# A change to a kernel

A Trainium2 kernel in Tile. Each change is traced through the code before it is run; then its result is given, and at the end why.

## The inputs

From the reference program:

~~~python
D_MODEL = 1024
BATCH = 1
SEQ = 1024
DEPTH = 2
GRID_W = 64
CTX_LEN = 256
N_MIXERS = 3
EPS = 1e-6
F32 = jnp.float32
M_EXPAND = 2
M_DI = M_EXPAND * D_MODEL
M_HEADDIM = 64
M_NH = M_DI // M_HEADDIM
M_NG = 8
M_HPG = M_NH // M_NG
M_NS = 128
M_CONV_W = 5
M_CHUNK = 128
M_CONV_CH = M_DI + 2 * M_NG * M_NS
M_IN = M_DI + M_CONV_CH + 2 * M_NH
A_HEADDIM = 64
A_NH = D_MODEL // A_HEADDIM
A_NKV = 4
A_REP = A_NH // A_NKV
A_W = A_NH * A_HEADDIM
A_KW = A_NKV * A_HEADDIM
A_IN = 2 * A_W + 2 * A_KW
A_QBLOCK = 128
ROPE_BASE = 10000.0
S_DI = D_MODEL
S_GROUP = 16
S_NG = S_DI // S_GROUP
S_P = 64
N_A = (DEPTH + N_MIXERS - 1) // N_MIXERS
N_B = (DEPTH + N_MIXERS - 2) // N_MIXERS
N_C = DEPTH // N_MIXERS
kernel_name = 'hybrid_ssd_gqa_s5_diffusion_trunk'
~~~

The reference program's inputs, by name, type and shape:

~~~text
x: float32 [1, 1024, 1024]
c: float32 [1, 1024]
ctx: float32 [1, 256, 1024]
c_ctx: float32 [1024]
norm_w: float32 [2, 1024]
mod_w: float32 [2, 1024, 3072]
mod_b: float32 [2, 3072]
final_norm_w: float32 [1024]
m_in_w: float32 [1, 1024, 6208]
m_conv_w: float32 [1, 5, 4096]
m_conv_b: float32 [1, 4096]
m_a_log: float32 [1, 2, 32]
m_dt_bias: float32 [1, 2, 32]
m_d: float32 [1, 32]
m_norm_w: float32 [1, 2048]
m_out_w: float32 [1, 2048, 1024]
a_in_w: float32 [1, 1024, 2560]
a_q_norm: float32 [1, 64]
a_k_norm: float32 [1, 64]
a_out_w: float32 [1, 1024, 1024]
s_in_w: float32 [0, 1024, 2048]
s_lambda_re: float32 [0, 2, 64, 64]
s_lambda_im: float32 [0, 2, 64, 64]
s_log_step: float32 [0, 2, 64]
s_b_re: float32 [0, 2, 64, 64, 16]
s_b_im: float32 [0, 2, 64, 64, 16]
s_c_re: float32 [0, 2, 64, 16, 64]
s_c_im: float32 [0, 2, 64, 16, 64]
s_d: float32 [0, 1024]
s_glu_w: float32 [0, 1024, 1024]
s_glu_b: float32 [0, 1024]
s_out_w: float32 [0, 1024, 1024]
~~~

## The kernel

This version passes the check below. Parts that the changes do not touch are left out, as marked.

~~~python
import heapq
from contextlib import ExitStack
from types import SimpleNamespace
import concourse.bass as bass
import concourse.tile as tile
from concourse import mybir
FT = mybir.dt.float32
FR = mybir.dt.float32r
I32 = mybir.dt.int32
AF = mybir.ActivationFunctionType
OP = mybir.AluOpType
AX = mybir.AxisListType
PSUM = bass.MemoryType.PSUM
DRAM = bass.MemoryType.DRAM
D = 1024
NT = 10
TOK = 128 * NT
KT = D // 128
EPS = 1e-6
NEVER = -1e30
NG = 8
UW = TOK + 6
CW = TOK + 2
BLOCKS = ((0, 2), (2, 6), (6, 10))
NBLK = ((0, 256), (256, 768), (768, 1280))
SUM_POOL = (0, 1, 2, 3, 5, 6, 8)
WE = 4
SC_ACT, LO_POOL = (1, 4, 7), (0, 3, 6)
ORDER = [("c", 0, q) for q in range(4)] + [("z", 0, 0)]
for g_ in range(1, 8):
    ORDER += [("c", g_, 0), ("c", g_, 1), ("z", 0, 0)] + [("z", 0, 0)] * (g_ in (2, 4, 6)) + [("c", g_, 2), ("c", g_, 3)]
ORDER += [("z", 0, 0)] * 5
NCH, NLAB = 6, 3
# ... lines 34 to 40 stand in the diff
    def __init__(self, rings):
        self.free, self.ops, self.turns, self.given = dict(rings), [], {}, {}
    def hold(self, ring):
        self.turns[ring] = self.turns.get(ring, 0) + 1
        return SimpleNamespace(ring=ring, users=0, n=self.turns[ring])
    def count(self, ring):
        return self.turns[ring] - 1
    def turn(self, name):
        self.turns[name] = self.turns.get(name, 0) + 1
        return self.turns[name] % 2
    def op(self, eng, f, after=(), rank=0., us=.38, takes=(), uses=(), table=None, move=MOVE, small=False):
        takes = [(h, sum(x.ring == h.ring for x in takes[:i])) for i, h in enumerate(takes)]
        holds = list({id(h): h for h in (*(h for h, _ in takes), *uses)}.values())
        o = SimpleNamespace(eng=eng, f=f, after=[a for a in after if a], rank=rank, us=us, takes=takes, holds=holds,
                            table=table, end=None, n=len(self.ops), move=.05 if small else move)
        for h in holds:
            h.users += 1
        self.ops.append(o)
        return o
    def order(self):
        todo = {}
        for o in self.ops:
            todo.setdefault(o.eng, []).append(o)
        for q in todo.values():
            q.sort(key=lambda o: (o.rank, o.n))
        busy, table, moved, now, started, events = {e: 0. for e in todo}, {}, 0., 0., [], [0.]
        ends = []
        while any(todo.values()):
            now = heapq.heappop(events)
            while ends and ends[0][0] <= now + 1e-9:
                for h in heapq.heappop(ends)[2].holds:
                    h.users -= 1
                    if not h.users:
                        self.free[h.ring] += 1
            for e, q in todo.items():
# ... lines 76 to 78 left out
                for o in q:
                    if best and o.rank > best[0]:
                        break
                    if any(a.end is None or a.end + (0. if a.eng == e else LINK) > now + 1e-9 for a in o.after):
                        continue
                    if any(self.free[h.ring] <= i or h.ring not in ANY and h.n != self.given.get(h.ring, 0) + i + 1
                           for h, i in o.takes):
                        continue
                    r = o.rank + (SWITCH[e][0] if o.table and o.table != table.get(e) else 0.)
# ... lines 88 to 93 left out
                for h, _ in o.takes:
                    self.free[h.ring] -= 1
                    self.given[h.ring] = h.n
                us = o.us
                if o.table and o.table != table.get(e):
                    table[e], us = o.table, us + SWITCH[e][1]
                busy[e] = now + us
                o.end = busy[e]
                if e == "SP":
                    moved = max(moved, o.end) + o.move
                    o.end = moved + LAND
                started.append(o)
# ... lines 106 to 111 left out
def rows(ap, parts):
    return bass.AP(tensor=ap.tensor, offset=ap.offset, ap=[[0, parts]] + [list(d) for d in ap.ap])
def flat(ap):
    return ap.rearrange("p a b -> p (a b)")
def emit(tc, A, out):
    nc = tc.nc
    V, S, G, T, Q = nc.vector, nc.scalar, nc.gpsimd, nc.tensor, nc.sync
    left, right = ExitStack(), ExitStack()
    P0 = left.enter_context(tc.tile_pool(name="p0", bufs=1))
    DR = left.enter_context(tc.tile_pool(name="dr", bufs=1, space=DRAM))
    BIG = right.enter_context(tc.tile_pool(name="big", bufs=1, side="right"))
    def scratch(name, shape):
        return DR.tile(shape, FT, name=name)
    la_d = scratch("la_d", [NT, 64, 128])
    e_d = scratch("e_d", [64, TOK])
    y_d = scratch("y_d", [16, 128, TOK])
    z_d = scratch("z_d", [16, 128, TOK])
    h1_d = scratch("h1_d", [8, 128, D])
    q_d = DR.tile([2, 16, 64, 1024], FT, name="q_d")
    sg_d = scratch("sg_d", [8, 128, 1024])
    m_d = scratch("m_d", [2, 4096])
    def mm3(o, lh, ll, rh, rl, first, last):
        T.matmul(o, lh, rh, start=first, stop=False)
        T.matmul(o, lh, rl, start=False, stop=False)
        T.matmul(o, ll, rh, start=False, stop=last)
    class Ring:
# ... lines 138 to 140 left out
            return self.pool.tile([128, 512], FT, tag="wraw", bufs=self.raw, name="wraw")
        def split(self, w):
            hi = self.pool.tile([128, 512], FR, tag="whi", bufs=self.parts, name="whi")
            lo = self.pool.tile([128, 512], FR, tag="wlo", bufs=self.parts, name="wlo")
# ... lines 145 to 148 left out
        def load(self, src, w=None):
            w = self.raw_tile() if w is None else w
            Q.dma_start(w, src)
            return self.split(w)
    ones = P0.tile([128, 128], FT, name="ones")
    G.memset(ones, 1.0)
    ident = P0.tile([128, 128], FT, name="ident")
    G.affine_select(ident, ones, [[1, 128]], OP.is_equal, 0.0, base=0, channel_multiplier=-1)
    mhalf = P0.tile([128, 1], FT, name="mhalf")
# ... lines 158 to 164 left out
    mnw = P0.tile([128, 16], FT, name="mnw")
    gcol = [P0.tile([128, KT, 2], FT, name=f"gcol{i}") for i in range(2)]
    shcol = [P0.tile([128, KT, 2], FT, name=f"shcol{i}") for i in range(2)]
# ... lines 168 to 170 left out
    def rsq(pool, ssq, width, tag, bufs=3):
        n = ssq.shape[-1]
        r = pool.tile([128, n], FT, tag=tag, bufs=bufs, name="rsq")
        V.tensor_scalar(r, ssq, 1.0 / width, EPS, op0=OP.mult, op1=OP.add)
        G.tensor_tensor(r, r, mhalf.to_broadcast([128, n]), op=OP.pow)
        return r
    def mod_cols(i, shift, scale):
        V.tensor_copy(shcol[i], shift)
        V.scalar_tensor_tensor(gcol[i], scale, 1.0, normw[:, i, :, None].to_broadcast([128, KT, 2]),
                               op0=OP.add, op1=OP.mult)
    def both_parts():
        return [BIG.tile([128, KT, TOK], FR, tag=n, name=n) for n in ("inh", "inl")]
    WR = Ring(BIG, 2, 4)
# ... lines 184 to 186 left out
    def psum(tag, shape):
        return PS.tile(shape, FT, tag=tag, bufs=PSN[tag], name=tag)
# ... lines 189 to 203 left out
    plan = Plan({"piece": 20, "xt": 4, "raw": 4, "wraw": 2, "mraw": 2, "wparts": 4, "pj": 2, "ub": 2, "ch": NCH, "zs": 2, "tc": 2,
                 "st": 1, "yd": 1, "yo": 1, "xst": 1, "Bt": 1, "PV": 1, "xw": 3, "tm": 1, "lab": NLAB, "W0": 2, "W1": 2, "es": 3})
# ... lines 206 to 216 left out
    def small(rank, dst, src):
        return plan.op("SP", lambda: Q.dma_start(dst, src), [], rank, small=True)
    def sums():
        hold = [plan.hold(n) for n in ("st", "yo", "yd")]
        t, last = {}, None
        bias = P0.tile([128, 2, 16], FT, name="modbc")
        b = small(-990, bias, A["mod_bc"])
        for i in range(32):
            ch, kt = divmod(i, KT)
            hp = plan.hold("piece")
            def bring(i=i, ch=ch, kt=kt):
                if i == 0:
                    X["spare"] = BIG.tile([128, KT * TOK], FT, tag="inh", name="spare")
                w = X["spare"][:, (i % 20) * 512:(i % 20 + 1) * 512]
                Q.dma_start(w, A["mod_w"][0, kt * 128:(kt + 1) * 128, ch * 512:(ch + 1) * 512])
            def product(i=i, ch=ch, kt=kt):
                if i == 0:
                    t["p"] = [psum(n, [128, 4, 2]) for n in ("st", "yo", "yd", "yd")]
                w = X["spare"][:, (i % 20) * 512:(i % 20 + 1) * 512]
                for c in range(4):
                    T.matmul(t["p"][c][:, ch], w[:, c * 128:(c + 1) * 128], cc[:, kt], start=(kt == 0), stop=(kt == KT - 1))
            a = plan.op("SP", bring, first, -900 + i, takes=[hp])
            last = plan.op("PE", product, [a, last], -900 + i, .9, takes=hold if i == 0 else [], uses=hold + [hp])
# ... lines 240 to 248 left out
    def normalised(t, rank):
        hold, x = plan.hold("ch" if t < NCH else "xt"), {}
        js = plan.hold("junk")
        def bring():
            x["t"] = CH.tile([128, CW], FT, tag="ch", name="xt")[:, 0:D] if t < NCH else \
                pool["now"].tile([128, D], FT, tag="xt", bufs=4, name="xt")
            Q.dma_start(x["t"], A["ctx"][t * 128:(t + 1) * 128, :] if t < 2 else A["x"][(t - 2) * 128:(t - 1) * 128, :])
        def square():
            x["s"] = pool["now"].tile([128, 1], FT, tag="ssq", bufs=4, name="ssq")
            S.activation(pool["now"].tile([128, D], FT, tag="junk", bufs=1, name="junk"), x["t"], AF.Square, accum_out=x["s"])
        def mean():
            x["r"] = pool["now"].tile([128, 1], FT, tag="rs", bufs=4, name="rsq")
            V.tensor_scalar(x["r"], x["s"], 1.0 / D, EPS, op0=OP.mult, op1=OP.add)
# ... lines 262 to 264 left out
        a = plan.op("POOL", lambda: G.tensor_tensor(x["r"], x["r"], mhalf, op=OP.pow), [a], rank, .55)
        a = plan.op("DVE", lambda: V.tensor_scalar(x["t"], x["t"], x["r"], None, op0=OP.mult), [a], rank, 1.0, uses=[hold])
        return x, hold, a
    def modulated(b, xs, cols, rank):
        lo, hi = NBLK[b]
        n, j = hi - lo, int(lo == 0)
        for kt in range(KT):
            bank, raw, t = plan.hold("tc"), plan.hold("raw"), {}
            def turn(kt=kt, t=t):
                t["p"] = psum("tc", [128, 512])
                for i, x in enumerate(xs):
                    T.transpose(t["p"][:, i * 128:(i + 1) * 128], x[0]["t"][:, kt * 128:(kt + 1) * 128], ident)
            def modulate(kt=kt, t=t):
                x = t["x"] = pool["now"].tile([128, 512], FT, tag="raw", bufs=4, name="raw")[:, :n]
                if kt in SC_ACT:
                    S.activation(x, t["p"][:, :n], AF.Identity, bias=shcol[0][:, kt, j:j + 1], scale=gcol[0][:, kt, j:j + 1])
                else:
                    V.tensor_scalar(x, t["p"][:, :n], gcol[0][:, kt, j:j + 1], shcol[0][:, kt, j:j + 1], op0=OP.mult, op1=OP.add)
            def high(kt=kt, t=t):
                S.activation(X["inh"][:, kt, lo:hi], t["x"], AF.Copy)
            def low(kt=kt, t=t):
                (G if kt in LO_POOL else V).tensor_tensor(X["inl"][:, kt, lo:hi], t["x"], X["inh"][:, kt, lo:hi].bitcast(FT),
                                                          op=OP.subtract)
# ... lines 288 to 302 left out
        [(dskip[j * 64:(j + 1) * 64], bass.AP(tensor=A["m_d"].tensor, offset=A["m_d"].offset + j, ap=[[0, 64], [2, 16]]))
         for j in range(2)])]
    second = [plan.op("-", change("su2", reuse_waits="tile"), list(ready_in.values()), us=0.)]
# ... lines 306 to 315 left out
        raw, parts = plan.hold("wraw"), [plan.hold("wparts") for _ in range(2)]
        t = {}
        def bring():
            t["w"] = WR.raw_tile()
            Q.dma_start(t["w"], A["w_dt"])
        def halves(i):
            return t["w"][:, i * 256:(i + 1) * 256].rearrange("p (a b) -> p a b", a=4)
        def high(i):
            t[i] = BIG.tile([128, 4, 2, 64], FR, tag="whi", bufs=4, name="wd")
            S.activation(t[i][:, :, 0], halves(i), AF.Copy)
        def low(i):
            V.tensor_tensor(t[i][:, :, 1], halves(i), t[i][:, :, 0].bitcast(FT), op=OP.subtract)
        a = plan.op("SP", bring, [], DT_RANK - 40, takes=[raw])
        ws = []
# ... lines 330 to 332 left out
        done = []
        for b, (lo, hi) in enumerate(NBLK):
# ... lines 335 to 361 left out
            def turn(c0=c0, c1=c1, t=t):
                t["p"] = psum("tc", [128, 8, 2, 32])
                for c in range(c0, c1):
                    T.transpose(flat(t["p"][:, c - c0]), Y["dv"][:, c * 128:(c + 1) * 128], ident[0:64, 0:64])
            def keep(c0=c0, c1=c1, t=t):
                if not c0:
                    tab("v")
                V.tensor_copy(Y["v"][:, :, c0:c1, :].rearrange("p d c h -> p c d h"), t["p"][:, :c1 - c0])
# ... lines 370 to 401 left out
        tr = step("POOL", tri, [], .6)
# ... lines 403 to 410 left out
            def keep(d=d, t=t):
                if not d:
                    tab("la")
                V.tensor_copy(Y["la"][:, d], t["p"])
# ... lines 415 to 419 left out
            def total(d=d, t=t):
                t["p"] = psum("tc", [128, NT, 32])
                T.matmul(t["p"], ones, Y["dA"][:, d], start=True, stop=True)
# ... lines 423 to 433 left out
        a = step("DVE", lambda: V.tensor_tensor(te_t, te_t, Y["lnd"], op=OP.add), te + [ln], .82)
        te = step("ACT", lambda: S.activation(te_t, te_t, AF.Exp), [a], .76, table="exp")
        u = step("DVE", lambda: V.tensor_tensor(u_t, Y["lnd"], Y["la"], op=OP.subtract), las + [ln], .82)
        lac = step("DVE", lambda: V.tensor_copy(tab("lac", [128, NT, 2, 32]).rearrange("p c d h -> p d c h"), Y["la"]), las, .5)
# ... lines 438 to 440 left out
            def turn(c0=c0, c1=c1, t=t):
                t["p"] = psum("tc", [64, 4, 128])
                for c in range(c0, c1):
                    T.transpose(t["p"][:, c - c0, :], Y["lac"][:, c].rearrange("p d h -> p (d h)"), ident)
            def keep(c0=c0, c1=c1, t=t):
                if not c0:
                    tab("laT", [64, NT, 128])
                V.tensor_copy(Y["laT"][:, c0:c1], t["p"][:, :c1 - c0])
# ... lines 449 to 459 left out
    third = [plan.op("-", change("sp", reuse_waits="tile"), [la_op, e_op, te_op, u_op] + dec_ops, us=0.)]
    def load(src, after=(), rank=0., raws="wraw"):
        raw, parts, t = plan.hold(raws), plan.hold("wparts"), {}
        odd = plan.turn("wlo")
        def bring():
            t["w"] = WR.raw_tile()
            Q.dma_start(t["w"], src)
        def high():
            t["hi"] = BIG.tile([128, 512], FR, tag="whi", bufs=4, name="whi")
            t["lo"] = BIG.tile([128, 512], FR, tag="wlo", bufs=4, name="wlo")
            S.activation(t["hi"], t["w"], AF.Copy)
        def low():
            (G if odd else V).tensor_tensor(t["lo"], t["w"], t["hi"].bitcast(FT), op=OP.subtract)
# ... lines 473 to 479 left out
        for b, (lo, hi) in enumerate(NBLK):
# ... lines 481 to 495 left out
        for lo, hi, pt, bank, mm in project(16 + ct, rank):
# ... lines 497 to 513 left out
        for lo, hi, pt, bank, mm in project(zt, rank):
# ... lines 515 to 520 left out
    def mix(g, chs, rank):
        (x0, hx0, ax0), (x1, hx1, ax1), (bt, hb, ab), (ct, hc, ac) = chs
        xs, hx = (x0, x1), (hx0, hx1)
        h4 = slice(4 * g, 4 * g + 4)
        seq = [0.]
        def op(eng, f, after, us, **kw):
            seq[0] += .01
            return plan.op(eng, f, after, rank + seq[0], us, **kw)
# ... lines 529 to 531 left out
        order = (0, 1, 9, 2, 8, 3, 7, 4, 6, 5)
        def trans(n, c):
            t0, bank, t = tok0(c), plan.hold("tc"), {}
            def turn():
# ... lines 536 to 552 left out
        def state(i):
            bank, t, mms = plan.hold("st"), {}, []
            for d, c in ((0, i), (1, BORD[i])):
                hw = plan.hold("xw")
                def scale(d=d, c=c):
                    t[d] = pool["now"].tile([128, 4, 64], FT, tag="xw", bufs=3, name="xw")
                    G.tensor_tensor(t[d], s["xst"][:, c], te_t[:, d, c, h4][:, :, None].to_broadcast([128, 4, 64]), op=OP.mult)
                def product(d=d, c=c):
                    if d == 0:
                        t["st"] = psum("st", [128, 2, 4, 64])
                    T.matmul(flat(t["st"][:, d]), s["Bt"][:, c, :], flat(t[d]), start=True, stop=True)
                a = op("POOL", scale, [ready[c][0], te_op], .80, takes=[hw], uses=[hxst])
                mms.append(op("PE", product, [a, ready[c][1]] + mms, .44, takes=[bank] if d == 0 else [], uses=[bank, hw, hBt]))
            if i == 0:
                def keep():
                    s["PV"] = pool["now"].tile([128, 9, 2, 4, 64], FT, tag="PV", name="PV")
                    S.activation(s["PV"][:, 0], t["st"], AF.Copy)
# ... lines 570 to 577 left out
                pv[0] = op("DVE", lambda: V.tensor_tensor(s["PV"][:, i], t["tm"], t["st"], op=OP.add), [a] + mms, .68,
                           uses=[ht, hPV, bank])
        def wmat(c):
            t0, t, ws, bank = tok0(c), {}, [], plan.hold("tc")
            for d in range(2):
                hl, hw = plan.hold("lab"), plan.hold(f"W{d}")
                sgn = 1 - 2 * d
                def bring(d=d):
                    t["l", d] = pool["now"].tile([128, 4, 128], FT, tag="lab", bufs=NLAB, name="lab")
                    src = bass.AP(tensor=la_d.tensor, offset=la_d.offset + (c * 64 + d * 32 + g * 4) * 128,
                                  ap=[[0, 128], [1, 512]])
                    Q.dma_start(flat(t["l", d]), src)
# ... lines 590 to 605 left out
            a = op("DVE", lambda: V.tensor_tensor(t["w", 0], t["w", 0], t["w", 1], op=OP.add), [w[1] for w in ws], .75,
                   uses=[w[0] for w in ws])
            a = op("DVE", lambda: V.tensor_tensor(t["w", 0], t["w", 0], t["cb"][:, None, :].to_broadcast([128, 4, 128]),
                                                  op=OP.mult), [a, b], .68, uses=[ws[0][0], bank])
# ... lines 610 to 625 left out
        def inner(bi):
# ... lines 627 to 630 left out
            for q in range(2):
                def add(q=q):
# ... lines 633 to 636 left out
        def y_out(bi, q):
# ... lines 638 to 641 left out
            for d in range(2):
                he, hy = plan.hold("es"), plan.hold("yo")
# ... lines 644 to 646 left out
                def bring(d=d):
                    t["e", d] = pool["now"].tile([128, 512], FT, tag="es", bufs=3, name="es")
                    for j in range(2):
                        src = bass.AP(tensor=e_d.tensor, offset=e_d.offset + (d * 32 + 4 * g + 2 * q + j) * TOK + c0 * 128,
                                      ap=[[0, 64], [1, n]])
                        Q.dma_start(t["e", d][j * 64:(j + 1) * 64, :n], src)
# ... lines 653 to 662 left out
                last = g == NG - 1 and bi == 2
                eng, E, us = ("DVE", V, .75) if last else ("POOL", G, 1.5)
                if bi == 0:
                    eng, E, us = "DVE", V, .30
                def add(d=d, E=E, lo=lo, hi=hi):
# ... lines 668 to 694 left out
    done = [None]
    def mod_later(n, q, rank):
        i, ch = LATER[n]
        both = range(1 + (n < 6))
        for kt in (2 * q, 2 * q + 1):
            raw, t = plan.hold("mraw"), {}
            def bring(kt=kt, t=t):
                t["w"] = pool["now"].tile([128, 512], FT, tag="mraw", bufs=2, name="mraw")
                Q.dma_start(t["w"], A["mod_w"][i, kt * 128:(kt + 1) * 128, ch * 512:(ch + 1) * 512])
            def add(j, kt=kt, t=t):
                if kt == 0:
                    V.tensor_scalar(macc[j], t["w"], cc[:, kt, j:j + 1], None, op0=OP.mult)
                else:
                    V.scalar_tensor_tensor(macc[j], t["w"], cc[:, kt, j:j + 1], macc[j], op0=OP.mult, op1=OP.add)
            a = plan.op("SP", bring, third, rank - 20, takes=[raw])
            for j in both:
                done[0] = plan.op("DVE", lambda j=j, f=add: f(j), [a, done[0]], rank, .92, uses=[raw])
# ... lines 712 to 714 left out
        def bias():
            t["r"] = pool["now"].tile([128, 512], FT, tag="mraw", bufs=2, name="mr")
            Q.dma_start(t["r"][0:1], A["mod_b"][i:i + 1, ch * 512:(ch + 1) * 512])
        b = plan.op("SP", bias, third, rank, takes=[hr], small=True)
        last = []
        for j in both:
            hp, bank, w = plan.hold("wparts"), plan.hold("tc"), {}
            k = 32 * (j + 1)
            def plus(j=j):
                V.tensor_tensor(macc[j][0:1], macc[j][0:1], t["r"][0:1], op=OP.add)
            def high(j=j, w=w):
                w["hi"] = BIG.tile([128, 512], FR, tag="whi", bufs=4, name="whi")
                w["lo"] = BIG.tile([128, 512], FR, tag="wlo", bufs=4, name="wlo")
                S.activation(w["hi"], macc[j], AF.Copy)
            def low(j=j, w=w):
                V.tensor_tensor(w["lo"], macc[j], w["hi"].bitcast(FT), op=OP.subtract)
            def total(w=w):
                w["p"] = psum("tc", [128, 512])
                T.matmul(w["p"], onesr, w["hi"], start=True, stop=False)
                T.matmul(w["p"], onesr, w["lo"], start=False, stop=True)
            def keep(k=k, w=w):
                S.activation(t["r"][k:k + 1], w["p"][k:k + 1], AF.Copy)
            def store(j=j, k=k):
                Q.dma_start(m_d[j:j + 1, n * 512:(n + 1) * 512], t["r"][k:k + 1])
            a = plan.op("DVE", plus, [b, done[0]], rank, .70, uses=[hr])
            a = plan.op("ACT", high, [a], rank, .627, takes=[hp])
            a = plan.op("DVE", low, [a], rank, .80, uses=[hp])
            last.append(a)
            a = plan.op("PE", total, [a], rank, .47, takes=[bank], uses=[hp])
            a = plan.op("ACT", keep, [a], rank, .59, uses=[bank, hr])
            plan.op("SP", store, [a], rank, uses=[hr])
        done[0] = last[-1]
    chs, rank, zts = {}, 0., iter(range(16))
    for kind, g, q in ORDER:
        rank += 10
        if kind == "z":
            z_tile(next(zts), rank)
            continue
        chs.setdefault(g, []).append(conv_tile((2 * g, 2 * g + 1, 16 + g, 24 + g)[q], rank))
        mod_later(g, q, rank + LATE)
        if q == 3:
            mix(g, chs[g], rank + 1)
    with tc.manual_schedule():
        for f in plan.order():
            f()
    begun.pop().close()
    ssd.close()
    ssd_ps.close()
    p2, p2_ps = ExitStack(), ExitStack()
    PS = p2_ps.enter_context(tc.tile_pool(name="ps2", bufs=1, space=PSUM, reuse_waits="tile"))
    M2 = p2.enter_context(tc.tile_pool(name="m2", bufs=1, reuse_waits="tile"))
    work = [M2.tile([128, 5, 1024], FT, tag=n, name=f"work{n}") for n in ("kh", "kl")]
    work.append(M2.tile([128, 3, 1024], FT, tag="vv", name="workvv"))
    def psum(tag, shape):
        return PS.tile(shape, FT, tag=tag, bufs={"ob": 6, "tr": 2}[tag], name=tag)
    with ExitStack() as st:
# ... lines 771 to 790 stand in the diff
            V.scalar_tensor_tensor(h1, h1, rstd, xt, op0=OP.mult, op1=OP.add)
            if t >= 2:
                Q.dma_start(h1_d[t - 2], h1)
            ssq = M2.tile([128, 1], FT, tag="ssq", bufs=3, name="ssq")
            S.activation(xt, h1, AF.Square, accum_out=ssq)
# ... lines 796 to 879 stand in the diff
        def gate_weights(m):
            return [R3.load(A["wg"][m, :, h * 512:(h + 1) * 512]) for h in range(2)]
        wg = {m: gate_weights(m) for m in range(2)}
        rope = S3.tile([128, 8, 2, 64], FT, name="rope")
        Q.dma_start(rope, A["rope"])
        qkn = S3.tile([128, 2, 64], FT, name="qkn")
        Q.dma_start(qkn[:, 0], rows(A["q_norm"], 128))
        Q.dma_start(qkn[:, 1], rows(A["k_norm"], 128))
        V.tensor_scalar(qkn[:, 0], qkn[:, 0], 0.125, None, op0=OP.mult)
        tabs = []
        for i in range(2):
            tb = S3.tile([128, 8, 2, 64], FT, name="tabq") if i == 0 else rope
            wv = qkn[:, i].rearrange("p (a b d) -> p a b d", a=2, b=2)
            G.tensor_tensor(tb[:, :, 0], rope[:, :, 0], qkn[:, i][:, None, :].to_broadcast([128, 8, 64]), op=OP.mult)
            for b in range(2):
                for a in range(2):
                    o = a * 32 + b * 16
                    G.tensor_tensor(tb[:, :, 1, o:o + 16], rope[:, :, 1, o:o + 16],
                                    wv[:, a, 1 - b][:, None, :].to_broadcast([128, 8, 16]), op=OP.mult)
            tabs.append(tb)
        def chunk(ring, src):
            ps = [ring.load(src[:, i * 512:(i + 1) * 512]) for i in range(4)]
            return lambda kt: tuple(w[:, (kt % 2) * 256:(kt % 2 + 1) * 256] for w in ps[kt // 2])
        def project_tile(w, t):
            p = psum("ob", [128, 256])
            for kt in range(KT):
                wh, wl = w(kt)
                k = slice(t * 128, (t + 1) * 128)
                mm3(p, inh[:, kt, k], inl[:, kt, k], wh, wl, kt == 0, kt == KT - 1)
            return p
        def heads(p, t, which):
            sq = S3.tile([128, 4, 64], FT, tag="sr", bufs=3, name="sq")
            S.activation(sq.rearrange("p a b -> p (a b)"), p, AF.Square)
            ss = S3.tile([128, 4], FT, tag="ss", bufs=2, name="ss")
            V.tensor_reduce(ss, sq, AX.X, OP.add)
            r = rsq(S3, ss, 64, "rh")
            xn = S3.tile([128, 4, 64], FT, tag="xn", bufs=3, name="xn")
            V.tensor_tensor(xn, p.rearrange("p (a b) -> p a b", a=4), r[:, :, None].to_broadcast([128, 4, 64]),
                            op=OP.mult)
            xd = S3.tile([128, 4, 64], FT, tag="xd", bufs=5, name="xd")
            if t < 2:
                V.tensor_tensor(xd, xn, qkn[:, which][:, None, :].to_broadcast([128, 4, 64]), op=OP.mult)
            else:
                tb = tabs[which][:, t - 2]
                rot = S3.tile([128, 4, 64], FT, tag="sr", bufs=3, name="rot")
                x5 = xn.rearrange("p h (a b d) -> p h a b d", a=2, b=2)
                r5 = rot.rearrange("p h (a b d) -> p h a b d", a=2, b=2)
                s4 = tb[:, 1].rearrange("p (a b d) -> p a b d", a=2, b=2)
                for b in range(2):
                    G.tensor_tensor(r5[:, :, :, b], x5[:, :, :, 1 - b],
                                    s4[:, :, b][:, None].to_broadcast([128, 4, 2, 16]), op=OP.mult)
                V.tensor_tensor(xn, xn, tb[:, 0][:, None, :].to_broadcast([128, 4, 64]), op=OP.mult)
                V.tensor_tensor(xd, xn, rot, op=OP.add)
            return xd
        def turned(xd):
            pt = psum("tr", [128, 2, 128])
            for h in range(2):
                T.transpose(pt[:, h, :], flat(xd[:, 2 * h:2 * h + 2]), ident)
            return pt
        def lagged(first, second, tiles, lag=3):
            held = []
            for t in tiles:
                held.append((t, first(t)))
# ... lines 943 to 946 left out
        def gates():
            blocks = NBLK[1:]
            order = [(0, 0), (1, 0), (0, 1), (1, 1)] + [(m, b) for m in range(2, 8) for b in range(2)]
            for m, b in order:
# ... lines 951 to 953 left out
                p = psum("ob", [128, 512])
                for kt in range(KT):
# ... lines 956 to 973 left out
        def get_q(w, j, every):
            def get(t):
# ... lines 976 to 984 left out
        for _ in after:
# ... lines 986 to 999 left out
        def put_k(t, xd):
# ... lines 1001 to 1003 left out
            own = [[d[a * 64:(a + 1) * 64, a] for a in range(2)] for d in hs]
# ... lines 1005 to 1031 left out
        def max_tiles(u):
            return M2.tile([128, 2, 4, 3], FT, tag="mx", bufs=2, name="mx"), \
                nms[u % 2], M2.tile([8, 128], FR, tag="mt", bufs=2, name="mt")
# ... lines 1035 to 1060 left out
        def get_with(j, steps):
            get = get_q(chunk(WR, A["wq"][j]), j, int(j < 3))
# ... lines 1063 to 1071 left out
        for _ in fill:
# ... lines 1073 to 1075 left out
    right = ExitStack()
    WO = right.enter_context(tc.tile_pool(name="wo", bufs=1, side="right", reuse_waits="tile"))
    early = [WO.tile([128, WE, D], FR, name=n) for n in ("woh", "wol")]
    with ExitStack() as st:
        PS = st.enter_context(tc.tile_pool(name="ps4", bufs=1, space=PSUM, reuse_waits="tile"))
        S4 = st.enter_context(tc.tile_pool(name="s4", bufs=1, reuse_waits="tile"))
        def psum(tag, shape):
            return PS.tile(shape, FT, tag=tag, bufs={"sc": 3, "ot": 1, "dn": 1}[tag], name=tag)
        def pair():
            return psum("sc", [128, 2, 512])
        NP, NU = 6, len(units)
        plan = Plan({"q": 3, "sc": 3, "ot": 1, "dn": 1, "P": NP, "accP": 1, "accV": 1, "mx": 2, "rb": 2, "sg": 2, "ob": 2, "wr": 4})
        qs3.append([S4.tile([128, 512], FR, name=f"q2{i}") for i in range(3)])
        at = [S4.tile([128, 8, 512], FT, name=f"at{i}") for i in range(2)]
# ... lines 1090 to 1092 left out
        held, shifts, brought, finished, last_scores, turns = {}, {}, {}, {}, [], []
# ... lines 1094 to 1096 left out
        def queries(u):
# ... lines 1098 to 1103 left out
            brought[u] = plan.op("SP", lambda: load_queries(u, qs3[u % 3]), [setup] if u == 2 else [], 100 * u - 390, .8, takes=[held[u]],
                                 move=1.8)
        def maxima(u):
            x, q, R = qs3[u % 3], held[u], 100 * u - 130
            hm, t, rs = plan.hold("mx"), {}, []
# ... lines 1109 to 1122 left out
            def turn():
                t["p"] = psum("dn", [128, 512])[0:64, 0:128]
                T.transpose(t["p"], t["m"][1], ident)
# ... lines 1126 to 1128 left out
        def unit(u):
            b, p = units[u]
            kv, R, t = p // 2, 100 * u, {}
# ... lines 1132 to 1140 left out
                E, (k0, e0, h0), (kt, e1, h1), two = G if e == "POOL" else V, tiles[0], tiles[-1], len(tiles) == 2
                def add():
                    if two:
                        t[e] = S4.tile([128, 1024], FT, tag="acc" + e, bufs=1, name="acc")
# ... lines 1145 to 1181 left out
            a = plan.op("DVE", lambda: V.tensor_tensor(t["DVE"], t["DVE"], t["POOL"], op=OP.add), [t["aPOOL"], t["aDVE"]], R + 110, 1.3,
                        uses=list(ha.values()))
# ... lines 1184 to 1191 left out
            def keep():
                t["r"] = S4.tile([128, 512], FT, tag="rb", bufs=2, name="rb")
                S.activation(t["r"], t["d"], AF.Copy)
# ... lines 1195 to 1197 left out
            a = plan.op("POOL", lambda: G.tensor_tensor(t["r"], t["r"], t["g"], op=OP.mult), [a, g], R + 90, 1.4, uses=[hb, hg])
            finished[u] = plan.op("DVE", lambda: V.tensor_tensor(at[b][:, p], t["b"], t["r"], op=OP.mult), [a, ev], R + 90, .66,
                                  uses=[hb, he])
# ... lines 1201 to 1209 left out
        wparts, X4 = {}, {}
# ... lines 1211 to 1214 left out
        for kt in range(KT):
# ... lines 1216 to 1219 left out
                def bring(kt=kt, c=c, t=t):
                    t["w"] = WO.tile([128, 512], FT, tag="wr", bufs=4, name="wr")
                    Q.dma_start(t["w"], A["a_out_w"][kt * 128:(kt + 1) * 128, c])
# ... lines 1223 to 1233 left out
            def bring():
                tabs[i] = S4.tile([128, 1024], FT, tag="acc" + ("POOL", "DVE")[i], bufs=1, name="tab")
                Q.dma_start(tabs[i], rows(src, 128))
# ... lines 1237 to 1244 left out
            def high():
                x["h"] = p_tile(FR).rearrange("p (k t) -> p k t", k=KT)
                S.activation(x["h"], src, AF.Copy)
            def low():
                x["l"] = p_tile(FR).rearrange("p (k t) -> p k t", k=KT)
                V.tensor_tensor(x["l"], src, x["h"].bitcast(FT), op=OP.subtract)
# ... lines 1251 to 1264 left out
            def bring():
                for h in range(2):
                    x["1", h] = S4.tile([128, 512], FT, tag="sg", bufs=2, name="h1")
                    Q.dma_start(x["1", h], h1_d[t, :, h * 512:(h + 1) * 512])
# ... lines 1269 to 1279 left out
                def square(h=h):
                    S.activation(x["1", h], x["o", h], AF.Square, accum_out=x["s"][:, h:h + 1])
# ... lines 1282 to 1285 left out
            a = plan.op("DVE", lambda: V.tensor_tensor(x["s"][:, 0:1], x["s"][:, 0:1], x["s"][:, 1:2], op=OP.add), sq, R, .3)
            def mean():
                x["r"] = S4.tile([128, 1], FT, tag="rs", bufs=3, name="rsq")
                V.tensor_scalar(x["r"], x["s"][:, 0:1], 1.0 / D, EPS, op0=OP.mult, op1=OP.add)
            a = plan.op("DVE", mean, [a], R, .15)
            a = plan.op("POOL", lambda: G.tensor_tensor(x["r"], x["r"], mhalf, op=OP.pow), [a], R, .5)
            for h in range(2):
                c2 = slice(h * 512, (h + 1) * 512)
                e = plan.op("DVE", lambda h=h, c2=c2: V.scalar_tensor_tensor(x["o", h], x["o", h], x["r"], tabs[1][:, c2], op0=OP.mult,
                                                                            op1=OP.mult), [a, in_tabs[1]], R, .66, uses=[ho[h]])
# ... lines 1296 to 1346 left out
    arrays, A = {}, {}
# ... lines 1348 to 1355 left out
~~~

## The check

Each version is built for the chip and then run in the instruction-level simulator with its race detector on. The run must end, and the outputs must be finite and agree with the reference within bounds. A version can fail by a data race, a semaphore race, a deadlock, NaN or inf, wrong values, a read of memory that it has not written, or a refusal by the build. The simulator fills memory that was never written with NaN and refuses most reads of bytes that still belong to an earlier tile. Tile gives a tile its slot at its first write; tiles of one tag take their slots in the order in which the code first writes them, while other ready work may be reordered; a deadlock over slots is found when the kernel is built. The race detector takes semaphore waits and drains, with what follows from them, as order. Queue order serves between TensorE's matmuls and transposes, except in the row-tile case below; on another engine it does not order a compute instruction's write after an earlier compute instruction's read, whatever the distance. It also counts as data races, when nothing orders them, two engines on one PSUM bank and 32-partition quadrant, reads included; two matmuls from different row tiles of one tiling mode into one bank and quadrant; and two Pool instructions in which different Q7 cores both read or both write the same 16 partitions, the cores being counted from each operand's start partition. A wait on an engine's compute instruction covers its earlier compute instructions. Most reads of SBUF or PSUM bytes last written under another tensor's name are refused, padding included.

## Change 1, to the kernel above

~~~diff
--- before.py
+++ after.py
@@ -34,7 +34,7 @@
 URGENT, LATE, DT_RANK = 30., 40., 15.
 SWITCH = {"ACT": (8., 1.28), "PE": (15., .2)}
 LINK, MOVE, LAND = .5, .9, 2.6
-ANY = ("tc", "wparts", "pj", "sc", "dn")
+ANY = ("tc", "wparts", "pj", "sc", "dn", "tr")
 BORD = (1, 0, 9, 8, 7, 6, 5, 4, 3, 2)
 STEP_B = {c: i for i, c in enumerate(BORD)}
 class Plan:
@@ -771,20 +771,101 @@
         S2 = st.enter_context(tc.tile_pool(name="s2", bufs=1, reuse_waits="tile"))
         gts = [M2.tile([128, 1024], FT, tag=f"g{j}", name=f"gts{j}") for j in range(2)]
         raw6 = [work[2][:, i // 2, i % 2 * 512:(i % 2 + 1) * 512] for i in range(6)]
-        turn = [-1]
-        def piece():
-            turn[0] += 1
-            return raw6[turn[0] % 6]
         rt1 = work[1][0:4, 4]
         inh, inl = both_parts()
         R2 = Ring(S2, 1, 4)
-        def drain_tile(t, po):
-            h1 = work[0][:, t % 5]
-            g = gts[1 if t < 2 else 0]
-            V.tensor_tensor(h1[:, 0:512], po[0], g[:, 0:512], op=OP.mult)
-            S.activation(h1[:, 512:], po[1], AF.Copy)
-            G.tensor_tensor(h1[:, 512:], h1[:, 512:], g[:, 512:], op=OP.mult)
-            return h1
+        rings = {n + str(i): 1 for n, k in (("y", 3), ("yh", 3), ("raw", 6), ("h1", 5), ("x2", 2), ("w", 2)) for i in range(k)}
+        plan = Plan({**rings, "wa": 4, "wb": 4, "ob": 6, "tr": 2})
+        BLK2 = ((0, 4), (4, 7), (7, 10))
+        Z, rows_in, cols_in = {}, [], []
+        def context_rows():
+            a = [plan.op("SP", lambda i=i: Q.dma_start(rt1[2 * i:2 * i + 2], m_d[:, (i + 1) * 1024:(i + 2) * 1024]), [], 125, small=True)
+                 for i in range(2)]
+            gs = [plan.op("SP", lambda j=j: Q.dma_start(gts[j], rows(m_d[j, 0:1024], 128)), [], 126, move=1.75) for j in range(2)]
+            hold, t = plan.hold("tr"), {}
+            def turn():
+                t["p"] = psum("tr", [128, KT, 4])
+                for kt in range(KT):
+                    T.transpose(t["p"][:, kt, :], rt1[:, kt * 128:(kt + 1) * 128], ident[0:4, 0:4])
+            rows_in.extend(gs)
+            b = plan.op("PE", turn, a, 990, .6, takes=[hold])
+            cols_in.append(plan.op("DVE", lambda: mod_cols(1, t["p"][:, :, 0:2], t["p"][:, :, 2:4]), [b], 1000, .5, uses=[hold]))
+        def weights(b, kt, h, R):
+            n = (b * 16 + kt) * 2 + h
+            ring, own = ("wb", R2) if kt % 2 else ("wa", WR)
+            raw, parts, t = plan.hold(f"raw{n % 6}"), plan.hold(ring), {}
+            w = raw6[n % 6]
+            def high():
+                t["hi"] = own.pool.tile([128, 512], FR, tag="whi", bufs=4, name="whi")
+                t["lo"] = own.pool.tile([128, 512], FR, tag="wlo", bufs=4, name="wlo")
+                S.activation(t["hi"], w, AF.Copy)
+            def low(E):
+                E.tensor_tensor(t["lo"], w, t["hi"].bitcast(FT), op=OP.subtract)
+            a = plan.op("SP", lambda: Q.dma_start(w, A["m_out_w"][kt * 128:(kt + 1) * 128, h * 512:(h + 1) * 512]), [], R - 45, takes=[raw])
+            a = plan.op("ACT", high, [a], R - 30, .63, takes=[parts], uses=[raw])
+            pool = n % (2 if b == 0 else 4) == 1
+            return t, parts, plan.op(*(("POOL", lambda: low(G), [a], R - 30, 1.6) if pool else ("DVE", lambda: low(V), [a], R - 30, 1.2)),
+                                     uses=[raw, parts])
+        def gated(b, kt, R):
+            b0, b1 = BLK2[b]
+            n, wide = (b1 - b0) * 128, b == 0
+            k = (b + kt) % 3
+            hy, hh, t = plan.hold(f"y{k}"), plan.hold(f"yh{k}"), {}
+            acc = work[1][:, 3, (b == 1) * 512:((b == 1) + 1) * 512][:, :n]
+            def bring(n_, d):
+                t[n_] = S2.tile([128, 512], FT, tag=f"{n_}{k}", bufs=1, name=n_)[:, :n]
+                Q.dma_start(t[n_], d[kt, :, b0 * 128:b1 * 128])
+            def high():
+                t["h"] = S2.tile([128, 512], FR, tag=f"yh{k}", bufs=1, name="yh")[:, :n]
+                t["l"] = S2.tile([128, 512], FR, tag=f"yl{k}", bufs=1, name="yl")[:, :n]
+                S.activation(t["h"], t["yt"], AF.Copy, scale=mnw[:, kt:kt + 1])
+            def low():
+                V.scalar_tensor_tensor(t["l"], t["yt"], mnw[:, kt:kt + 1], t["h"].bitcast(FT), op0=OP.mult, op1=OP.subtract)
+            a = plan.op("SP", lambda: bring("yt", y_d), [], R - 50, takes=[hy])
+            c = plan.op("SP", lambda: bring("zt", z_d), [], R - 50, uses=[hy])
+            a = plan.op("POOL", lambda: G.tensor_tensor(t["yt"], t["yt"], t["zt"], op=OP.mult), [a, c], R - 40, 1.47 if wide else 1.27, uses=[hy])
+            h = plan.op("ACT", high, [a], R - 35, .71 if wide else .6, takes=[hh], uses=[hy])
+            l = plan.op("DVE", low, [h], R - 35, 1.3 if wide else 1.1, uses=[hy, hh])
+            q = Z.get(("acc", b), Z.get(("acc read", b - 2)))
+            if kt == 0:
+                Z["acc", b] = plan.op("ACT", lambda: S.activation(acc, t["yt"], AF.Square), [a, q], R - 20, .6, uses=[hy])
+            else:
+                s = plan.op("ACT", lambda: S.activation(t["zt"], t["yt"], AF.Square), [a], R - 20, .6, uses=[hy])
+                Z["acc", b] = plan.op("POOL", lambda: G.tensor_tensor(acc, acc, t["zt"], op=OP.add), [s, q], R - 10, 1.47 if wide else 1.13,
+                                      uses=[hy])
+            return t, hh, l
+        def products(b):
+            b0, b1 = BLK2[b]
+            banks = {(t, h): plan.hold("ob" if b1 - t < 4 else "tr") for t in range(b0, b1) for h in range(2)}
+            po, last = {}, {}
+            for kt in range(16):
+                R = 1000 * b + 20 * kt
+                y, hh, ly = gated(b, kt, R)
+                ws = [weights(b, kt, h, R) for h in range(2)]
+                for t in range(b0, b1):
+                    def product(t=t, kt=kt, y=y, ws=ws):
+                        k = slice((t - b0) * 128, (t - b0 + 1) * 128)
+                        for h in range(2):
+                            if not kt:
+                                po[t, h] = psum("ob" if b1 - t < 4 else "tr", [128, 512])
+                            w = ws[h][0]
+                            mm3(po[t, h], y["h"][:, k], y["l"][:, k], w["hi"], w["lo"], kt == 0, kt == 15)
+                    bs = [banks[t, h] for h in range(2)]
+                    last[t] = plan.op("PE", product, [last.get(t), ly] + [w[2] for w in ws], R + t - b0, 1.38, takes=[] if kt else bs,
+                                      uses=bs + [hh] + [w[1] for w in ws])
+            for t in range(b0, b1):
+                h1, hold = work[0][:, t % 5], plan.hold(f"h1{t % 5}")
+                g = gts[1 if t < 2 else 0]
+                R = 1000 * b + 320 + t
+                def left(t=t, h1=h1, g=g):
+                    V.tensor_tensor(h1[:, 0:512], po[t, 0], g[:, 0:512], op=OP.mult)
+                def right(t=t, h1=h1):
+                    S.activation(h1[:, 512:], po[t, 1], AF.Copy)
+                a = plan.op("DVE", left, [last[t]] + rows_in, R - 700, .68, takes=[hold], uses=[banks[t, 0]])
+                c = plan.op("ACT", right, [last[t]], R - 700, .6, uses=[banks[t, 1], hold])
+                c = plan.op("POOL", lambda h1=h1, g=g: G.tensor_tensor(h1[:, 512:], h1[:, 512:], g[:, 512:], op=OP.mult), [c] + rows_in, R - 700,
+                            1.46, uses=[hold])
+                Z["h1", t] = (h1, hold, [a, c])
         def residual(t, h1, rstd):
             xt = work[1][:, t % 2]
             Q.dma_start(xt, A["ctx"][t * 128:(t + 1) * 128, :] if t < 2 else A["x"][(t - 2) * 128:(t - 1) * 128, :])
@@ -796,84 +877,107 @@
             r = rsq(M2, ssq, D, "rs")
             V.tensor_scalar(xt, h1, r, None, op0=OP.mult)
             return xt
-        def next_input(t, xt):
-            j = 1 if t < 2 else 0
-            for h in range(2):
-                p = psum("tr", [128, 4, 128])
-                for i in range(4):
-                    T.transpose(p[:, i, :], xt[:, (h * 4 + i) * 128:(h * 4 + i + 1) * 128], ident)
-                w = work[1][:, 2, h * 512:(h + 1) * 512].rearrange("p (a b) -> p a b", a=4)
-                for i in range(4):
-                    kt = h * 4 + i
-                    if i % 2:
-                        S.activation(w[:, i], p[:, i], AF.Identity, bias=shcol[1][:, kt, j:j + 1],
-                                     scale=gcol[1][:, kt, j:j + 1])
-                    else:
-                        V.tensor_scalar(w[:, i], p[:, i], gcol[1][:, kt, j:j + 1], shcol[1][:, kt, j:j + 1],
-                                        op0=OP.mult, op1=OP.add)
-                ih = inh[:, h * 4:h * 4 + 4, t * 128:(t + 1) * 128]
-                S.activation(ih, w, AF.Copy)
-                V.tensor_tensor(inl[:, h * 4:h * 4 + 4, t * 128:(t + 1) * 128], w, ih.bitcast(FT), op=OP.subtract)
-        def closing(b0, b1, h1s, acc):
-            if b0 == 0:
-                c = psum("tr", [128, KT, 4])
-                for kt in range(KT):
-                    T.transpose(c[:, kt, :], rt1[:, kt * 128:(kt + 1) * 128], ident[0:4, 0:4])
-                mod_cols(1, c[:, :, 0:2], c[:, :, 2:4])
+        def turn_half(t, xt, h):
+            p = psum("tr", [128, 4, 128])
+            for i in range(4):
+                T.transpose(p[:, i, :], xt[:, (h * 4 + i) * 128:(h * 4 + i + 1) * 128], ident)
+            return p
+        def modulate(t, h, i, p):
+            w, j, kt = work[1][:, 2, h * 512 + i * 128:h * 512 + (i + 1) * 128], 1 if t < 2 else 0, h * 4 + i
+            if i % 2:
+                S.activation(w, p[:, i], AF.Identity, bias=shcol[1][:, kt, j:j + 1], scale=gcol[1][:, kt, j:j + 1])
+            else:
+                V.tensor_scalar(w, p[:, i], gcol[1][:, kt, j:j + 1], shcol[1][:, kt, j:j + 1], op0=OP.mult, op1=OP.add)
+        def parts_of(t, h):
+            w = work[1][:, 2, h * 512:(h + 1) * 512].rearrange("p (a b) -> p a b", a=4)
+            ih = inh[:, h * 4:h * 4 + 4, t * 128:(t + 1) * 128]
+            il = inl[:, h * 4:h * 4 + 4, t * 128:(t + 1) * 128]
+            return (lambda: S.activation(ih, w, AF.Copy)), (lambda: V.tensor_tensor(il, w, ih.bitcast(FT), op=OP.subtract))
+        def sums(b, p):
+            b0, b1 = BLK2[b]
+            acc = work[1][:, 3, (b == 1) * 512:((b == 1) + 1) * 512]
+            for t in range(b0, b1):
+                T.matmul(p[:, t - b0:t - b0 + 1], acc[:, (t - b0) * 128:(t - b0 + 1) * 128], ones[:, 0:1], start=True, stop=True)
+        def closing(b):
+            b0, b1 = BLK2[b]
+            n, R, t = b1 - b0, 1000 * (b + 1), {}
+            bank = plan.hold("tr")
+            def total():
+                t["p"] = psum("tr", [128, 4])
+                sums(b, t["p"])
+            def keep():
+                t["s"] = M2.tile([128, 4], FT, tag="ssy", bufs=2, name="ssy")
+                V.tensor_copy(t["s"][:, :n], t["p"][:, :n])
+            def mean():
+                t["r"] = M2.tile([128, n], FT, tag="rsy", bufs=2, name="rsq")
+                V.tensor_scalar(t["r"], t["s"][:, :n], 1.0 / (2 * D), EPS, op0=OP.mult, op1=OP.add)
+            a = Z["acc read", b] = plan.op("PE", total, [Z["acc", b]], R - 400, .5, takes=[bank])
+            a = plan.op("DVE", keep, [a], R - 400, .2, uses=[bank])
+            a = plan.op("DVE", mean, [a], R - 400, .3)
+            root = plan.op("POOL", lambda: G.tensor_tensor(t["r"], t["r"], mhalf.to_broadcast([128, n]), op=OP.pow), [a], R - 400, 1.2)
+            for i in range(b0, b1):
+                R = 1000 * (b + 1) + 60 * (i - b0)
+                h1, hold, done = Z["h1", i]
+                hx, x = plan.hold(f"x2{i % 2}"), {}
+                xt = work[1][:, i % 2]
+                def bring(i=i, xt=xt):
+                    Q.dma_start(xt, A["ctx"][i * 128:(i + 1) * 128, :] if i < 2 else A["x"][(i - 2) * 128:(i - 1) * 128, :])
+                def plus(i=i, xt=xt, h1=h1):
+                    V.scalar_tensor_tensor(h1, h1, t["r"][:, i - b0:i - b0 + 1], xt, op0=OP.mult, op1=OP.add)
+                def square(xt=xt, h1=h1, x=x):
+                    x["s"] = M2.tile([128, 1], FT, tag="ssq", bufs=3, name="ssq")
+                    S.activation(xt, h1, AF.Square, accum_out=x["s"])
+                def mean1(x=x):
+                    x["r"] = M2.tile([128, 1], FT, tag="rs", bufs=3, name="rsq")
+                    V.tensor_scalar(x["r"], x["s"], 1.0 / D, EPS, op0=OP.mult, op1=OP.add)
+                a = plan.op("SP", bring, [], R - 60, takes=[hx], move=1.75)
+                a = plan.op("DVE", plus, [a, root] + done, R, 1.74, uses=[hx, hold])
+                if i >= 2:
+                    plan.op("SP", lambda i=i, h1=h1: Q.dma_start(h1_d[i - 2], h1), [a], R, uses=[hold], move=1.75)
+                a = plan.op("ACT", square, [a], R, 1.25, uses=[hx, hold])
+                a = plan.op("DVE", mean1, [a], R, .15)
+                a = plan.op("POOL", lambda x=x: G.tensor_tensor(x["r"], x["r"], mhalf, op=OP.pow), [a], R - 60, .65)
+                a = plan.op("DVE", lambda x=x, xt=xt, h1=h1: V.tensor_scalar(xt, h1, x["r"], None, op0=OP.mult), [a], R, 1.4, uses=[hx, hold])
+                for h in range(2):
+                    bank, hw, p = plan.hold("tr"), plan.hold(f"w{h}"), {}
+                    def turn(i=i, h=h, xt=xt, p=p):
+                        p["p"] = turn_half(i, xt, h)
+                    c = plan.op("PE", turn, [a], R, .44, takes=[bank], uses=[hx])
+                    ms = [plan.op("ACT" if k % 2 else "DVE", lambda i=i, h=h, k=k, p=p: modulate(i, h, k, p["p"]), [c] + cols_in, R,
+                                  .45 if k % 2 else .4, takes=[] if k else [hw], uses=[bank, hw]) for k in range(4)]
+                    hi, lo = parts_of(i, h)
+                    c = plan.op("ACT", hi, ms, R, .62, uses=[hw])
+                    plan.op("DVE", lo, [c], R, .96, uses=[hw])
+        products(0)
+        context_rows()
+        products(1)
+        closing(0)
+        products(2)
+        closing(1)
+        with tc.manual_schedule():
+            for f in plan.order():
+                f()
+        def last_closing():
+            b0, b1 = BLK2[2]
             ssq = M2.tile([128, 4], FT, tag="ssy", bufs=2, name="ssy")
             pss = psum("tr", [128, 4])
-            for t in range(b0, b1):
-                T.matmul(pss[:, t - b0:t - b0 + 1], acc[:, (t - b0) * 128:(t - b0 + 1) * 128], ones[:, 0:1],
-                         start=True, stop=True)
+            sums(2, pss)
             V.tensor_copy(ssq[:, :b1 - b0], pss[:, :b1 - b0])
             r = rsq(M2, ssq[:, :b1 - b0], 2 * D, "rsy", 2)
             yield
             xn = None
             for t in range(b0, b1 + 1):
-                nxt = residual(t, h1s[t], r[:, t - b0:t - b0 + 1]) if t < b1 else None
+                nxt = residual(t, Z["h1", t][0], r[:, t - b0:t - b0 + 1]) if t < b1 else None
                 if xn is not None:
-                    next_input(t - 1, xn)
+                    for h in range(2):
+                        p = turn_half(t - 1, xn, h)
+                        for i in range(4):
+                            modulate(t - 1, h, i, p)
+                        for f in parts_of(t - 1, h):
+                            f()
                 xn = nxt
                 yield
-        after = iter(())
-        for b0, b1 in ((0, 4), (4, 7), (7, 10)):
-            n = (b1 - b0) * 128
-            po = {(t, h): psum("ob" if b1 - t < 4 else "tr", [128, 512]) for t in range(b0, b1) for h in range(2)}
-            acc = work[1][:, 3, (b0 == 4) * 512:((b0 == 4) + 1) * 512]
-            for kt in range(16):
-                if kt >= 2 and kt % 2 == 0:
-                    next(after, None)
-                yt = S2.tile([128, 512], FT, tag=f"yt{(b0 + b0 // 7 + kt) % 3}", bufs=1, name="yt")
-                zt = S2.tile([128, 512], FT, tag=f"zt{(b0 + b0 // 7 + kt) % 3}", bufs=1, name="zt")
-                Q.dma_start(yt[:, :n], y_d[kt, :, b0 * 128:b1 * 128])
-                Q.dma_start(zt[:, :n], z_d[kt, :, b0 * 128:b1 * 128])
-                G.tensor_tensor(yt[:, :n], yt[:, :n], zt[:, :n], op=OP.mult)
-                if kt == 0:
-                    S.activation(acc[:, :n], yt[:, :n], AF.Square)
-                else:
-                    S.activation(zt[:, :n], yt[:, :n], AF.Square)
-                    G.tensor_tensor(acc[:, :n], acc[:, :n], zt[:, :n], op=OP.add)
-                yh = S2.tile([128, 512], FR, tag=f"yh{(b0 + b0 // 7 + kt) % 3}", bufs=1, name="yh")
-                yl = S2.tile([128, 512], FR, tag=f"yl{(b0 + b0 // 7 + kt) % 3}", bufs=1, name="yl")
-                S.activation(yh[:, :n], yt[:, :n], AF.Copy, scale=mnw[:, kt:kt + 1])
-                V.scalar_tensor_tensor(yl[:, :n], yt[:, :n], mnw[:, kt:kt + 1], yh[:, :n].bitcast(FT), op0=OP.mult,
-                                       op1=OP.subtract)
-                if b0 == 0 and kt == 6:
-                    for i in range(2):
-                        Q.dma_start(rt1[2 * i:2 * i + 2], m_d[:, (i + 1) * 1024:(i + 2) * 1024])
-                    for j in range(2):
-                        Q.dma_start(gts[j], rows(m_d[j, 0:1024], 128))
-                w = [(R2 if kt % 2 and b0 + kt > 1 else WR).load(A["m_out_w"][kt * 128:(kt + 1) * 128, h * 512:(h + 1) * 512],
-                                                                      piece() if b0 + kt else None)
-                     for h in range(2)]
-                for t in range(b0, b1):
-                    k = slice((t - b0) * 128, (t - b0 + 1) * 128)
-                    for h in range(2):
-                        mm3(po[t, h], yh[:, k], yl[:, k], w[h][0], w[h][1], kt == 0, kt == 15)
-            h1s = {t: drain_tile(t, [po[t, 0], po[t, 1]]) for t in range(b0, b1)}
-            for _ in after:
-                pass
-            after = closing(b0, b1, h1s, acc)
+        after = last_closing()
     with ExitStack() as st:
         S3 = st.enter_context(tc.tile_pool(name="s3", bufs=1, reuse_waits="tile"))
         R3 = Ring(S3, 2, 4)
~~~

### Trace

**Step 1. Hunks in order.**
- `ANY` gains `"tr"`: turns of PSUM tag `tr` (2 banks) may be taken in any order.
- `piece`, `drain_tile`, `next_input`, the old `closing` and the block loop go. A new `Plan` has rings `y0..2`, `yh0..2`, `raw0..5`, `h10..4`, `x20..1`, `w0..1` of one turn each, with `wa` 4, `wb` 4, `ob` 6, `tr` 2.
- `context_rows` covers `rt1`, `gts`, a `tr` bank and `mod_cols`.
- `weights` covers `raw6` and tags `whi`/`wlo` of two pools.
- `gated` covers tags `yt{k}`, `zt{k}`, `yh{k}`, `yl{k}` (each `bufs=1`) and the accumulator halves of `work[1][:,3]`.
- `products` covers `ob`/`tr` banks and `h1` in `work[0]`.
- `turn_half`, `modulate`, `parts_of`, `sums` and `closing` cover `work[1][:,0:3]`, `inh`, `inl`. `last_closing` replaces the final generator.

**Step 2. What the planner enforces.** An operation is eligible when its `after` entries have ended and when, for each `h` in `o.takes`, `self.free[h.ring]` suffices and the turn number matches. `uses` enters only `holds` and `h.users`, which set when a turn is returned. So an operation that only uses a turn is not delayed until someone takes it. The order of starting (`started.append(o)`) is the order in which the instructions are written under `manual_schedule`. A scan that meets an ineligible operation does `continue`, so later ranks may pass it. Lines 76-78, 88-93 and 106-111 are left out.

**Step 3. PSUM turns.** Block 0: `b1 - t < 4` is false only for t=0, so t=0 takes both `tr` banks and t=1..3 take six `ob`. Blocks 1 and 2 take ob turns 7..12 and 13..18, in order. Could the context transpose at rank 990 take a `tr` bank first? It needs only the row loads, and its bank returns after `mod_cols`, which waits on nothing in block 0. Either order makes progress. The accumulators are one matmul chain per bank, with `kt == 0` starting each.

**Step 4. Accumulator halves.** Blocks 0 and 2 share columns 0:512. Does block 2 overwrite before block 0's sum? `q = Z.get(("acc", b), Z.get(("acc read", b - 2)))` gives the `total` of closing(0), which is built before `products(2)`. The first square of block 2 follows it. Closed.

**Step 5. Weights.** Index n=0..5 is kt=0..2; n=6 (kt=3) takes `raw0` and waits for n=0's high and low. `takes=[parts]` is on `high`, which creates both tiles, and `low` comes after it. The `lo` tiles may be first written out of creation order, but at most four turns per ring are live. Closed.

**Step 6. The gated loads.** Two lines load:
`a = plan.op("SP", lambda: bring("yt", y_d), [], R - 50, takes=[hy])`
`c = plan.op("SP", lambda: bring("zt", z_d), [], R - 50, uses=[hy])`
The second has an empty `after` and no `takes`. Is anything holding it behind the first? By Step 2, nothing printed does: the `zt` load is eligible at time 0 for every kt and block, ordered only by rank.

**Step 7. First trips on SP.** kt=0: yt, zt at rank -50, weights at -45. kt=1: -30 and -25. kt=2: -10 and -5. That is 12 loads of .38 us issue, until about 4.6 us. At kt=3 (k=0, rank 10), `yt` needs turn 2 of `y0`. Turn 1 is used by the multiply, `high`, `low` and the square of kt=0. The first data lands at about 1.8 + 2.6, LINK adds .5, the multiply ends near 6.4, `high` near 7.6 and `low` near 9.4. So `y0` is not returned before about 9.4 us. Weights n=6 need `raw0`, which is in use until roughly 7 to 9 us. SP therefore passes `yt` of kt=3 and takes the `zt` of kt=3 at about 4.6. It goes on with the `zt` loads of kt=4, 5, 6, 7, at .38 us each, with whatever weight loads become ready. The `zt` of kt=6 starts near 6 us, some 3 us before `yt` of kt=3 can.

**Step 8. What that order means for tag `zt0`.** The tag has `bufs=1`. Its first tiles are kt=0, 3, 6 in block 0. SP's order holds: zt(3), zt(4), zt(5), zt(6), ..., then yt(3). zt(3) gets the slot after zt(0)'s accessor, the multiply of kt=0, whose loads are ahead on SP; that is possible. zt(6) needs zt(3) released. zt(3)'s accessors are `G.tensor_tensor(t["yt"], t["yt"], t["zt"], op=OP.mult)`, then the square that overwrites it and the add that reads it. The multiply needs yt(3), whose DMA stands behind zt(6) on the same SP queue. Under `tc.manual_schedule()` SP issues its instructions in the order written, and one that has to wait holds up everything written after it, so SP stops at zt(6). The cycle is: SP at zt(6) → release of zt(3) → multiply(3) → yt(3) → SP after zt(6).

**Step 9. Could the multiply avoid the old tile?** It holds `t["zt"]` of its own kt, so it is an accessor of the first of the two tiles. Renaming does not help with one slot. Could the planner stop by itself? Its own model sees no slot for `zt`, so it finishes cleanly and the cycle is left to the build. The unseen lines 76-78 could bound how far SP runs ahead; nothing printed shows this.

**Step 10. `w` halves in closing.** Only k=0 has `takes=[] if k else [hw]`. k=1 on ACT waits for the transpose and `cols_in`, not for k=0. With tile i+1 already normalised, its transpose can begin when the bank of (i,0) returns at T, making k=1 ready at T+.94, while `lo` of (i,0) cannot start before about T+1.1. So new columns 128:256 could be written before the old `lo` reads them, giving a finite wrong `inl`. Contention on ACT can hide this; it is possible, not certain.

**Step 11. Remaining places.** `h1` turns: t=5 waits for t=0's closing through `takes=[hold]`, and `plus` depends on `done`. `x2` is taken by `bring`. `sums` is rebound after the first plan ran, so the earlier function is not disturbed. Pool operands are all in SBUF.

**Step 12. Weighing.** Two faults share one form, a turn used without being taken. The `w` one would give wrong values if its timing occurs. The `zt` one is met at build time, in the first block, and by the printed planner its margin is several microseconds. The forecast is a slot deadlock found by the build, with wrong values as the fallback should an unseen line limit SP.

Verdict before the run: it deadlocks (chance of passing: 13 in 100).

### Result

The version deadlocked.

~~~text
DeadlockException: Deadlock detected!
Tile wraw_12625 (needed by I-12626, InstDMACopy from kernel.py::151) is waiting for a slot of tag 'wraw' (without tag= or offset=, a tile's tag is its name) of pool 'big' (bufs=2); all of that tag's slots are held by wraw_12613, wraw_12619.
Tile zt_10328 (needed by I-10329, InstDMACopy from kernel.py::817) is waiting for a slot of tag 'zt0' of pool 's2' (bufs=1); all of that tag's slots are held by zt_10321.
If the tiles on a line above must be live at the same time, raise bufs= for their tag or give some of them another tag.
  line 1456, in kernel: with tile.TileContext(nc, schedule_with_timeline_sim=True) as tc:
~~~

## Trying a fix

Step 8 found it: `zt_10328` lacks the one `zt0` slot of pool `s2`, held by `zt_10321`. The `wraw` line of pool `big` is likely a consequence. A take must precede both loads. Step 10's `w` halves share the slip, as does `right`, which uses `h1` before `left` takes it.

~~~diff
--- before.py
+++ after.py
@@ -822,7 +822,6 @@
             def low():
                 V.scalar_tensor_tensor(t["l"], t["yt"], mnw[:, kt:kt + 1], t["h"].bitcast(FT), op0=OP.mult, op1=OP.subtract)
-            a = plan.op("SP", lambda: bring("yt", y_d), [], R - 50, takes=[hy])
-            c = plan.op("SP", lambda: bring("zt", z_d), [], R - 50, uses=[hy])
-            a = plan.op("POOL", lambda: G.tensor_tensor(t["yt"], t["yt"], t["zt"], op=OP.mult), [a, c], R - 40, 1.47 if wide else 1.27, uses=[hy])
+            a = plan.op("SP", lambda: (bring("yt", y_d), bring("zt", z_d)), [], R - 50, .76, takes=[hy], move=1.8)
+            a = plan.op("POOL", lambda: G.tensor_tensor(t["yt"], t["yt"], t["zt"], op=OP.mult), [a], R - 40, 1.47 if wide else 1.27, uses=[hy])
             h = plan.op("ACT", high, [a], R - 35, .71 if wide else .6, takes=[hh], uses=[hy])
             l = plan.op("DVE", low, [h], R - 35, 1.3 if wide else 1.1, uses=[hy, hh])
@@ -863,5 +862,5 @@
                     S.activation(h1[:, 512:], po[t, 1], AF.Copy)
                 a = plan.op("DVE", left, [last[t]] + rows_in, R - 700, .68, takes=[hold], uses=[banks[t, 0]])
-                c = plan.op("ACT", right, [last[t]], R - 700, .6, uses=[banks[t, 1], hold])
+                c = plan.op("ACT", right, [last[t], a], R - 700, .6, uses=[banks[t, 1], hold])
                 c = plan.op("POOL", lambda h1=h1, g=g: G.tensor_tensor(h1[:, 512:], h1[:, 512:], g[:, 512:], op=OP.mult), [c] + rows_in, R - 700,
                             1.46, uses=[hold])
@@ -943,7 +942,7 @@
                     def turn(i=i, h=h, xt=xt, p=p):
                         p["p"] = turn_half(i, xt, h)
-                    c = plan.op("PE", turn, [a], R, .44, takes=[bank], uses=[hx])
+                    c = plan.op("PE", turn, [a], R, .44, takes=[bank, hw], uses=[hx])
                     ms = [plan.op("ACT" if k % 2 else "DVE", lambda i=i, h=h, k=k, p=p: modulate(i, h, k, p["p"]), [c] + cols_in, R,
-                                  .45 if k % 2 else .4, takes=[] if k else [hw], uses=[bank, hw]) for k in range(4)]
+                                  .45 if k % 2 else .4, uses=[bank, hw]) for k in range(4)]
                     hi, lo = parts_of(i, h)
                     c = plan.op("ACT", hi, ms, R, .62, uses=[hw])
~~~

One SP operation now takes `hy` and issues both loads, so `zt` of kt=6 cannot be written down before the last use of kt=3. The transpose takes its `w` half with its bank, and `right` follows the take in `left`. All takes keep construction order, so no new cycle is seen. The remaining risk is a separate fault behind the `wraw` line or in a left-out part, which the first deadlock may have hidden. Chance of passing: 82 in 100.

The patched version passed the check.

The run confirms that the patched version builds and passes in the simulator (it was not run on a chip). It does not prove the hunks for `w` and `right`, which no run tested alone. The patch cures the fault. It gives up starting `zt` apart from `yt`, and, in the planner's model, the overlap of `right` with `left`. The fix text's "All takes keep construction order" is false: `ANY` frees `tr`. The `wraw` reading stays a guess.

## Why change 1 failed

In `order`, only `takes` is tested against `self.free` and the turn number; `uses` merely delays the return of a turn. Where several tiles pass through a one-slot tag, and something that the earlier tile's last use needs can stand behind the new tile's first write on the same queue, an operation that first writes one of them must therefore take its turn, follow the take, or follow the earlier tile's last use. The rule comes from the code of `order`. Before the change, the block loop wrote the `yt` and `zt` loads of one `kt` together, ahead of those of the next `kt`, and stood outside `tc.manual_schedule()`, so no planner's order put the `zt` load of kt=6 ahead of the `yt` load of kt=3.

On a chip. The build stops while the instructions are being ordered, so no program exists and nothing reaches a chip.

The trace in hindsight. Steps 6 to 8 decided it, and they hold. Step 7's "That is 12 loads of .38 us issue" is right: four per kt for three kt, 4.56 us. Its "1.8 + 2.6" leaves out the first .38 us of issue: by the printed model the pair lands at 4.78 us, and the later times of that chain shift by as much, which only widens the margin. Its microseconds rest on the printed model with lines left out; step 9 says so for the bound on SP. The first result settles that no unseen line prevented the run-ahead. Step 10's doubt about `takes=[] if k else [hw]` is closed in the patched version, where the transpose takes the half; no run showed it as a fault. Step 11's `takes=[hold]` for `h1` covers `left` only: `right` merely used the turn until the patch put it behind `left`.

To carry over. When loads are handed to a planner that reorders them by rank, check that every operation that first writes a tile of a one-slot tag through which several tiles pass takes the turn, follows the one that does, or follows the earlier tile's last use; an operation that only uses the turn can be started ahead of it on the same queue.
